# A change to a kernel

A Trainium2 kernel in raw Bass for eight cores. Each change is traced through the code before it is run; then its result is given, and at the end why.

## The inputs

From the reference program:

~~~python
D_MODEL = 1024
BATCH = 4
SEQ = 4096
DEPTH = 1
CTX_LEN = 256
GRID_W = 64
CONV_WIDTH = D_MODEL
CONV_K = 3
RET_HEADS = 8
RET_DV = D_MODEL // RET_HEADS
RET_DK = RET_DV // 2
RET_QK_WIDTH = RET_HEADS * RET_DK
RET_V_WIDTH = RET_HEADS * RET_DV
CHUNK = 128
ROPE_BASE = 10000.0
EPS = 1e-6
IN_WIDTHS = (CONV_WIDTH, CONV_WIDTH, CONV_WIDTH, CONV_WIDTH,
             RET_QK_WIDTH, RET_QK_WIDTH, RET_V_WIDTH, RET_V_WIDTH, D_MODEL, D_MODEL)
SPLIT_POINTS = tuple(int(s) for s in np.cumsum(IN_WIDTHS)[:-1])
IN_WIDTH = int(sum(IN_WIDTHS))
kernel_name = "hybrid_conv_retention_dit_block"
def setup_inputs(seed: int = 0) -> dict:
    key = jax.random.key(seed)
    ks = jax.random.split(key, 20)
    f32 = jnp.float32
    nrm = lambda k, shape, s: jax.random.normal(k, shape, f32) * s
    base_gamma = 1.0 - 2.0 ** (-5.0 - np.arange(RET_HEADS, dtype=np.float32))
    base_logit = jnp.asarray(np.log(base_gamma / (1.0 - base_gamma)), f32)
    decay_logit = base_logit[None, None, :] + nrm(ks[10], (DEPTH, 2, RET_HEADS), 0.1)
    return {
        "x": nrm(ks[0], (BATCH, SEQ, D_MODEL), 1.0),
        "c": nrm(ks[1], (BATCH, D_MODEL), 1.0),
        "ctx": nrm(ks[2], (BATCH, CTX_LEN, D_MODEL), 1.0),
        "c_ctx": nrm(ks[3], (D_MODEL,), 1.0),
        "norm_w": 1.0 + nrm(ks[4], (DEPTH, D_MODEL), 0.02),
        "ada_w": nrm(ks[5], (DEPTH, D_MODEL, 3 * D_MODEL), 0.5 * D_MODEL ** -0.5),
        "ada_b": nrm(ks[6], (DEPTH, 3 * D_MODEL), 0.02),
        "w_in": nrm(ks[7], (DEPTH, D_MODEL, IN_WIDTH), D_MODEL ** -0.5),
        "conv_w": nrm(ks[8], (DEPTH, CONV_K, CONV_WIDTH), CONV_K ** -0.5),
        "conv_b": nrm(ks[9], (DEPTH, CONV_WIDTH), 0.02),
        "decay_logit": decay_logit,
        "gn_w": 1.0 + nrm(ks[11], (DEPTH, RET_V_WIDTH), 0.02),
        "w_a": nrm(ks[12], (DEPTH, CONV_WIDTH, D_MODEL), CONV_WIDTH ** -0.5),
        "w_b": nrm(ks[13], (DEPTH, RET_V_WIDTH, D_MODEL), RET_V_WIDTH ** -0.5),
        "w_out": nrm(ks[14], (DEPTH, D_MODEL, D_MODEL), D_MODEL ** -0.5),
        "final_norm_w": 1.0 + nrm(ks[15], (D_MODEL,), 0.02),
    }
~~~

## The kernel

This version passes the check below. Parts that the changes do not touch are left out, as marked.

~~~python
import contextlib
import numpy as np
import concourse.bass as bass
import concourse.mybir as mybir
from concourse.bass_utils import run_bass_kernel_spmd
F32 = mybir.dt.float32
BF16 = mybir.dt.bfloat16
AF = mybir.ActivationFunctionType
ALU = mybir.AluOpType
D = 1024
SEQ = 4096
HALF = 2048
NCH = 16
EPS = 1e-6
H = 8
O_H, O_BG, O_CG, O_ZA, O_Q, O_K, O_V, O_ZB, O_GA, O_GB = 0, 1024, 2048, 3072, 4096, 4608, 5120, 6144, 7168, 8192
PAIR = [(16 + 2 * p, 17 + 2 * p) for p in range(8)] + [(0, 1)] + [(2 * p, 2 * p + 1) for p in range(7, -1, -1)]
CTX, OWN = 8, 9
def is_ctx(idx):
    return idx == CTX
XC_SLOT = [s % 8 for s in range(16)] + [0, 1] + [2 * (p % 2) + c for p in range(7, -1, -1) for c in range(2)]
XC_PREV = [max([t for t in range(s) if XC_SLOT[t] == XC_SLOT[s]], default=None) for s in range(34)]
XC_LANDED = [16 * XC_SLOT[:s + 1].count(XC_SLOT[s]) for s in range(34)]
ROPE_SLOT = {16 + c: c % 6 for c in range(16)}
for _i, _n in enumerate(n for p in range(7, -1, -1) for n in (2 * p + 1, 2 * p)):
    ROPE_SLOT[_n] = (16 + _i) % 6
ROPE_ORDER = [n for p in range(8) for n in PAIR[p]] + [n for i in range(OWN, OWN + 8) for n in PAIR[i]]
ROPE_PREV, ROPE_LANDED = {}, {}
for _i, _n in enumerate(ROPE_ORDER):
    _same = [m for m in ROPE_ORDER[:_i] if ROPE_SLOT[m] == ROPE_SLOT[_n]]
    ROPE_PREV[_n] = _same[-1] if _same else None
    ROPE_LANDED[_n] = 16 * (len(_same) + 1)
QROPE_LANDED = [16 * ([ROPE_SLOT[m] for m in ROPE_ORDER].count((n + 2) % 3) + n // 3 + 1) for n in range(NCH)]
# ... lines 34 to 42 stand in the diff
        tb = nb - 1
        z = nb if nb < 4 else None
        order = [("gb", tb, 2), ("gb", tb, 3), ("zb", z, 0), ("zb", z, 1), ("zb", z, 2), ("zb", z, 3),
                 ("zb", z, 4), ("zb", z, 5), ("wb", tb, 0), ("gb", tb, 4), ("wb", tb, 1), ("gb", tb, 5),
                 ("wb", tb, 2), ("gb", tb, 6), ("wb", tb, 3), ("gb", tb, 7), ("zb", z, 7), ("zb", z, 6),
                 ("wb", tb, 4), ("wb", tb, 5), ("wb", tb, 6), ("wb", tb, 7), ("gb", z, 0), ("gb", z, 1)]
        for i in range(4):
            plan[4 * nb + i + 1] = [g if g[1] is not None else None for g in order[6 * i:6 * i + 6]]
    plan[4] = [("gb", 0, 2), None, ("gb", 0, 3), None, None, None]
    plan[5][0:2] = [None, None]
    early = {0: [("zb", 0, 2), ("zb", 0, 3), ("zb", 0, 4)], 1: [("zb", 0, 5), ("zb", 0, 6), None],
             2: [("zb", 0, 7), ("gb", 0, 0), None], 3: [("gb", 0, 1), None, None]}
    ring = (5, 3, 4)
    used = [0]
    def bank():
        used[0] += 1
        return ring[(used[0] - 1) % 3]
# ... lines 60 to 69 stand in the diff
            g = [x + (bank(),) if x else None for x in plan[n]]
            fill[n] = [[g[0]], [g[1]], [], [g[2], g[3]], [g[4], g[5]]] if n < NCH - 2 else [[g[0], g[1]], [g[2]], [], [g[3]], [g[4], g[5]]]
        fill[n] = [[g for g in place if g] for place in fill[n]]
    late = [x for n in range(16, 21) for x in plan[n] if x]
    late = [x + (((5, 0) if i < 8 else (3, 0, 5, 4))[i % (2 if i < 8 else 4)],) for i, x in enumerate(late)]
# ... lines 75 to 81 stand in the diff
MIX_AT = {g: i + 1 for i, g in enumerate(MIX)}
OUT_AFTER = {}
for _tb in range(4):
    _end = max(i for i, (t, _) in enumerate(MIX) if t == _tb) + 2
    OUT_AFTER[min(_end, 31)] = _tb
SEMAPHORES = (
    "consts dpn adaf0 adaf1 adaf2 adaf3 wk wq wv wzb wgb wb gate_w wo_w fnw_row gate_row out_a out_b tr0 tr1 tr2 tr3 "
    "xc0 xc1 xc2 xc3 xc4 xc5 xc6 xc7 rope0 rope1 rope2 rope3 rope4 rope5 "
    "slab0 slab1 slab2 slab3 xn0 xn1 xn2 xn3 xn4 xn5 "
    "vec_t mod_mm tok_t okey g_mm ksum_mm ck cv kvc gst k_mm v_mm kv_mm kt_mm q_mm qt_mm sc_mm ret_mm zb_mm gb_mm wb_mm "
    "hcg_mm halo_mm bgza_mm gate_mm ga_mm wa_mm out_mm "
    "tab_a cast_a sq xs aff_a ksum gtmp ck_sb cv_sb F0 v_sb stf kT_sb qdT_a Fst norm sz sig h_sb hh cv0 sza sg esq "
    "tab_d cast_d mod aff_d okey_cs okey_r xmTh gT R0 key_cs key_r R q_cs q_r Fadd PT bn bna var8 mean8 rT b1 mix_b "
    "cgh_z cgh cgh_h c1 conv t1 scR gate wo_s td res y "
    "ms rs kfo gT0 kfc stb kfb qfb Fmul rstd nmr A mix e_part e_ms e_rs"
).split()
def build_program():
    nc = bass.Bass("TRN2", target_bir_lowering=False, dynamic_dma_scratch_size=8192)
    def din(name, shape):
        return nc.dram_tensor(name, list(shape), F32, kind="ExternalInput").ap()
    x_d = din("x", (SEQ, D))
    ctx_d = din("ctx", (256, D))
    vecs_d = din("vecs", (11, D))
    ada_d = din("ada_w", (6, 128, 4096))
    wk_d = din("w_k", (128, 4096))
    wq_d = din("w_q", (128, 4096))
    wv_d = din("w_v", (128, 8192))
    wzb_d = din("w_zb", (128, 8192))
    wgb_d = din("w_gb", (128, 8192))
    wb_d = din("w_b", (128, 8192))
    wo_d = din("w_out", (2, 128, 4096))
    wA_d = din("w_conv", (4, 4, 128, 2048))
    wM_d = din("w_mix", (4, 2, 128, 2048))
    dl_d = din("dl", (1, 16))
    fnw_d = din("fnw", (1, D))
    ident_d = din("ident", (128, 128))
    dpn_d = din("dpn", (128, 512))
    pidx_d = din("pidx", (128, 22))
    rope_d = din("rope", (32, 128, 128))
    out_d = nc.dram_tensor("out", [HALF, D], F32, kind="ExternalOutput").ap()
    es = contextlib.ExitStack()
    with es:
        S = {name: es.enter_context(nc.semaphore(name)) for name in SEMAPHORES}
        PS = [es.enter_context(nc.psum_tensor(f"P{i}", [128, 512], F32)) for i in range(8)]
        def pf(i):
            return PS[i][:, :]
        def pb(i):
            return PS[i][:, :].bitcast(BF16)
        ROPE = 3584
        TMP = ROPE + 3 * 512
        QDT = TMP + 16384
        XMT = TMP + 18432
# ... lines 134 to 139 left out
        WB = WZB + 16384
        WGB = WB + 16384
        EX = WGB + 16384
        END = EX + 8192
        assert END <= 215 * 1024
        REG = []
        for nm, lo, hi in (("cm", 0, TMP), ("tm", TMP, XMT), ("xmt", XMT, VB), ("vb", VB, KT), ("kz", KT, ST), ("st", ST, WQ), ("wt", WQ, EX), ("ex", EX, END)):
            REG.append((lo, hi, es.enter_context(nc.sbuf_tensor(nm, [128, (hi - lo) // 2], BF16))))
        def at(off, shape, dt):
            esz = 2 if dt == BF16 else 4
            n = int(np.prod(shape[1:]))
            lo, hi, mem = next(r for r in REG if r[0] <= off < r[1])
            assert off % 4 == 0 and off + n * esz <= hi, (off, shape)
            ap = mem[:, (off - lo) // 2:(off - lo + n * esz) // 2]
            if dt != BF16:
                ap = ap.bitcast(dt)
            if len(shape) == 3:
                ap = ap.rearrange("p (a b) -> p a b", a=shape[1])
            elif len(shape) == 4:
                ap = ap.rearrange("p (a b c) -> p a b c", a=shape[1], b=shape[2])
            return ap
# ... lines 161 to 194 left out
        ropet = [at(ROPE + i * 512 if i < 3 else QDT + (i - 2) * 512, [128, 128], F32) for i in range(6)]
        kdeco = at(QDT, [128, 16, 8], F32)
        qdT = [at(QDT, [128, 8, 128], BF16), at(EX, [128, 8, 128], BF16)]
        MT = at(TMP, [128, 2, 4, 128], F32)
        RF = at(TMP + 4096, [128, 8, 128], F32)
        kc = at(TMP + 8192, [128, 8, 64], BF16)
        ks = at(TMP + 9216, [128, 8, 64], BF16)
        k_rb = [at(TMP + 10240 + i * 1024 if i < 2 else EX + 6144 + (i - 2) * 1024, [128, 8, 64], BF16) for i in range(4)]
        kfb = [at(TMP + 12288 + i * 2048, [128, 8, 128], BF16) for i in range(2)]
        PT = at(EX + 2048, [128, 2, 4, 128], BF16)
        q_rb = at(TMP + 10240, [128, 8, 64], BF16)
        qfb = at(TMP + 12288, [128, 8, 128], BF16)
        qf_1 = at(EX + 4096, [128, 8, 128], BF16)
        q_r1 = at(EX + 7168, [128, 8, 64], BF16)
        retn = at(TMP + 14336, [128, 1024], BF16)
        xm = [at(XMT + b * 8192, [128, 8, 512], BF16) for b in range(4)]
        vb = at(VB, [128, 16, 1024], BF16)
        kT = at(KT, [128, 16, 4, 128], BF16)
        sig = [at((EX + 4096, EX + 6144, KT, KT + 2048)[i], [128, 512], F32) for i in range(4)]
        sz = at(SZ, [128, 8, 512], F32)
        st = at(ST, [128, 16, 1024], BF16)
        mb = at(ST, [128, 4, 4096], BF16)
        wq = at(WQ, [128, 8, 512], BF16)
        wzb = at(WZB, [128, 8, 1024], BF16)
        wb = at(WB, [128, 8, 1024], BF16)
        wgb = at(WGB, [128, 8, 1024], BF16)
        wv = at(WB, [128, 8, 1024], BF16)
        wk = at(WGB, [128, 8, 512], BF16)
        xs4 = [at(WGB + 8192 + i * 2048, [128, 1024], BF16) for i in range(4)]
        xc = [at((SZ if i < 4 else WZB - 16384) + i * 4096, [128, 1024], F32) for i in range(8)]
        xso = [at(VB + i * 2048, [128, 1024], BF16) for i in range(16)]
        kfo = [at(KT + i * 1024, [128, 512], BF16) for i in range(16)]
        adaf = [at(o, [128, 4096], F32) for o in (ST, ST + 16384, WB, WZB)]
        adas = [at(KT + (i % 2) * 8192, [128, 8, 512], BF16) for i in range(4)] + [at(WB + i * 8192, [128, 8, 512], BF16) for i in range(2)]
        gT = at(ST, [128, 8, 576], BF16)
        ksum = at(ST + 9216, [128, 512], F32)
        gtmp = [at(ST + 11264 + i * 2048, [128, 512], F32) for i in range(2)]
        vtmp = [at(ST + 16384 + i * 2048, [128, 1024], BF16) for i in range(2)]
        vrow = at(WQ, [128, 1024], F32)
        dpn = at(WQ + 4096, [128, 512], F32)
        marg = at(WQ, [128, 8, 128], F32)
        diag = at(WQ + 6144, [128, 128], F32)
        dlb = at(WQ + 6656, [128, 16], F32)
        tmp16 = at(WQ + 6912, [128, 16], F32)
        bufA = at(KT, [128, 8, 2048], BF16)
        slab = [at(VB + i * 4096, [128, 8, 256], BF16) for i in range(8)]
        cgh = [at(WQ + i * 8448, [128, 2050], F32) for i in range(2)]
        h_sb = [at(WQ + 16896 + i * 2048, [128, 512], F32) for i in range(2)]
        c0 = [at(TMP + i * 4096, [128, 1024], F32) for i in range(2)]
        c1 = at(TMP + 8192, [128, 1024], F32)
        sza = [at(TMP + 12288 + i * 2048, [128, 512], F32) for i in range(2)]
        t1 = [at(WGB + i * 4096, [128, 1024], F32) for i in range(2)]
# ... lines 247 to 254 stand in the diff
        def xs(s):
            if s < 16:
                return xso[s]
            return xs4[s - 16 if s < 18 else XC_SLOT[s]]
        def xm_at(idx):
            if idx < CTX:
                return xm[(idx // 2) % 2], 256 * (idx % 2)
            if idx == CTX:
                return xm[1], 0
            a = PAIR[idx][0]
            return xm[a // 4], 128 * (a % 4)
        def lhs(idx, c, k):
            blk, lo = xm_at(idx)
            return blk[:, k, lo + c * 128:lo + (c + 1) * 128]
        def view(tb, c):
            return vb[:, 4 * tb:4 * tb + 4, :].rearrange("p n (i c t) -> p (n i) c t", i=4, c=8)[:, :, c, :]
        def heads(ap, dec):
            return ap, dec.unsqueeze(2).broadcast_to([128, 8, 64])
        KV = (5, 6)
        def tok_banks(idx):
            return (0, 1) if idx <= OWN else (0, 2)
        def pe(e):
            held = {b: () for b in range(8)}
            def mm8(b, lhs_, rhs_, wid=512):
                ins = None
                for k in range(8):
                    ins = e.matmul(pf(b)[:, 0:wid], lhsT=lhs_(k), rhs=rhs_(k), start=(k == 0), stop=(k == 7))
                return ins
            def empty(*banks):
                for b in banks:
                    for name, value in held[b]:
                        e.wait_ge(S[name], value)
            e.wait_ge(S["consts"], 64)
            for k in range(8):
                ins = e.transpose(out=pf(6)[:, k * 16:k * 16 + 11], in_=vrow[0:11, k * 128:(k + 1) * 128], identity=identf[0:11, 0:11])
            ins.then_inc(S["vec_t"], 1)
            held[6] = (("tab_d", 2),)
            for i in range(4):
                e.wait_ge(S["cast_d"], i + 1)
                e.wait_ge(S["cast_a"], i + 1)
                for c4 in range(4):
                    o = (i * 4 + c4) * 2
                    for k in range(8):
                        ins = e.matmul(pf(7)[:, o:o + 2], lhsT=adas[i][:, k, c4 * 128:(c4 + 1) * 128], rhs=scT[:, k, :], start=(k == 0), stop=(k == 7))
# ... lines 299 to 426 left out
            def query_t(n):
                empty(0)
                e.wait_ge(S["qfb"], n + 1)
                for h in range(8):
                    ins = e.transpose(out=pb(0)[:, h * 128:(h + 1) * 128], in_=(qfb if n else qf_1)[:, h, :], identity=identb)
                ins.then_inc(S["qt_mm"], 1)
                held[0] = (("qdT_a", n + 1),)
            def zb(tb, c, b):
                empty(b)
                mm8(b, lambda k: wzb[:, k, c * 128:(c + 1) * 128], lambda k: xm[tb][:, k, :]).then_inc(S["zb_mm"], 1)
                held[b] = (("sz", 8 * tb + c + 1),)
            def gb(tb, c, b):
                if tb == 0 and c == 0:
                    e.wait_ge(S["wgb"], 16)
                empty(b)
                mm8(b, lambda k: wgb[:, k, c * 128:(c + 1) * 128], lambda k: xm[tb][:, k, :]).then_inc(S["gb_mm"], 1)
                held[b] = (("sig", 8 * tb + c + 1),)
            def wb_(tb, c, b):
                if c == 0:
                    e.wait_ge(S["b1"], 8 * tb + 8)
                    if tb == 0:
                        e.wait_ge(S["wb"], 16)
                empty(b)
                mm8(b, lambda k: wb[:, k, c * 128:(c + 1) * 128], lambda k: view(tb, k)).then_inc(S["wb_mm"], 1)
                held[b] = (("mix_b", 8 * tb + c + 1),)
            def fill(groups):
                for kind, tb, c, b in groups:
                    {"zb": zb, "gb": gb, "wb": wb_}[kind](tb, c, b)
            for i in range(8):
                idx = OWN + i
                hi, lo = PAIR[idx][1], PAIR[idx][0]
                modulated(idx)
                keyval(idx, 1)
                if i:
                    kv(hi + 1)
                    key_t(hi + 1)
                if i < 7:
                    tok_t(idx + 1)
                    keyval(idx, 0)
                    kv(hi)
                    key_t(hi)
            e.wait_ge(S["wq"], 16)
            query(0)
            keyval(OWN + 7, 0)
            kv(1)
            key_t(1)
            e.wait_ge(S["wzb"], 16)
            zb(0, 0, 3)
            query_t(0)
            kv(0)
            key_t(0)
# ... lines 478 to 484 stand in the diff
                for h in range(8):
                    par, hp = h % 2, h // 2
                    b0 = 64 * par
                    ins = e.matmul(pf(sp[par])[:, hp * 128:(hp + 1) * 128], lhsT=kT[b0:b0 + 64, n, hp, :], rhs=qdT[n % 2][b0:b0 + 64, h, :],
                                   start=True, stop=True)
                ins.then_inc(S["sc_mm"], 1)
                held[sp[0]] = held[sp[1]] = (("PT", n + 1),)
            def outputs(n):
                rp = RET_PAIR[n]
                e.wait_ge(S["stb"], own(n))
                e.wait_ge(S["Fst"], n + 1)
                e.wait_ge(S["PT"], n + 1)
                for q in range(2):
                    empty(rp[q])
                    for h in range(4 * q, 4 * q + 4):
                        o = pf(rp[q])[:, (h % 4) * 128:(h % 4 + 1) * 128]
                        e.matmul(o, lhsT=PT[:, h % 2, h // 2, :], rhs=vb[:, n, h * 128:(h + 1) * 128], start=True, stop=False)
                        ins = e.matmul(o, lhsT=qdT[n % 2][:, h, :], rhs=st[:, n, h * 128:(h + 1) * 128], start=False, stop=True)
                    ins.then_inc(S["ret_mm"], 1)
                    held[rp[q]] = (("norm", 2 * n + q + 1),)
            def next_queries(n):
                if n + 1 < NCH:
                    query_t(n + 1)
                if n + 2 < NCH:
                    query(n + 2)
            for n in range(NCH):
                scores(n)
                if n:
                    next_queries(n)
                fill(FILL[n][0])
                outputs(n)
                if n == 0:
                    next_queries(n)
                fill(FILL[n][1])
                fill(FILL[n][2])
                fill(FILL[n][3])
                fill(FILL[n][4])
            def hcg(ct, tb):
                s0 = (ct // 2 % 2) * 4
                c2 = (ct % 2) * 128
                i = 4 * ct + tb + (4 * ct if ct else 0)
                pa, pc = cpair(i)
                if tb == 0 and ct % 2 == 0:
                    e.wait_ge(S[f"slab{s0 // 2}"], 32 * (ct // 4 + 1))
# ... lines 529 to 554 left out
            fill(LATE[0:6])
            hcg(0, 1)
            fill(LATE[6:8])
# ... lines 558 to 560 left out
            fill(LATE[8:])
# ... lines 562 to 575 left out
            def ga(i):
# ... lines 577 to 584 left out
                held[b] = (("sg", i + 1),)
            def wa(i):
# ... lines 587 to 591 left out
                for k in range(8):
                    if i == 0 and k in (0, 7):
                        e.wait_ge(S["A"], 13 if k == 0 else 15)
                    if tb == 2 and ct == 0 and k == 7:
                        e.wait_ge(S["A"], 16)
                    ins = e.matmul(pf(b), lhsT=slab[s0][:, k, c2:c2 + 128], rhs=bufA[:, k, tb * 512:(tb + 1) * 512], start=(k == 0), stop=(k == 7))
                ins.then_inc(S["wa_mm"], 1)
                held[b] = (("td", i + 1),)
            def out(jx):
# ... lines 601 to 604 left out
                if jx == 15:
                    for qt, b in enumerate(pp + (4, 5)):
# ... lines 607 to 632 left out
        def act(e):
# ... lines 634 to 747 left out
                    if i < 6:
                        scaled(idx + 2)
                    fstates(hi)
                    key_t(hi)
            values(0)
            fstates(1)
            key_t(1)
            def gate_z(tb, c, b):
                e.wait_ge(S["zb_mm"], 8 * tb + c + 1)
                if tb:
                    e.wait_ge(S["b1"], 8 * (tb - 1) + c + 1)
                e.activation(out=sz[:, c, :], in_=pf(b), func=AF.Silu).then_inc(S["sz"], 1)
            def gate_b(tb, c, b):
                e.wait_ge(S["gb_mm"], 8 * tb + c + 1)
                if 8 * tb + c >= 4:
                    e.wait_ge(S["mix_b"], 8 * tb + c - 3)
                e.activation(out=sig[c % 4], in_=pf(b), func=AF.Tanh, scale=0.5).then_inc(S["sig"], 1)
            def query_t(n):
                e.wait_ge(S["qt_mm"], n + 1)
                e.activation(out=qdT[n % 2], in_=pb(0).rearrange("p (a b) -> p a b", a=8), func=AF.Copy).then_inc(S["qdT_a"], 1)
            def fill(groups):
                for kind, tb, c, b in groups:
                    if kind == "zb":
                        gate_z(tb, c, b)
                    elif kind == "gb":
                        gate_b(tb, c, b)
            gate_z(0, 0, 3)
            query_t(0)
            fstates(0)
            key_t(0)
            gate_z(0, 1, 4)
            def fstate(n):
                if n:
                    e.wait_ge(S["Fadd"], n)
                else:
                    e.wait_ge(S["F0"], 1)
                e.activation(out=st[0:64, n, :], in_=RF[0:64].rearrange("p a b -> p (a b)"), func=AF.Copy).then_inc(S["Fst"], 1)
            def normed(n):
                if n:
                    e.wait_ge(S["rT"], n)
                for q in range(2):
                    e.wait_ge(S["nmr"], 2 * n + q + 1)
                    for h in range(4 * q, 4 * q + 4):
                        ins = e.activation(out=retn[:, h * 128:(h + 1) * 128], in_=pf(RET_PAIR[n][q])[:, (h % 4) * 128:(h % 4 + 1) * 128],
                                           func=AF.Identity, scale=rstd8[:, h:h + 1], bias=nmr8[:, h:h + 1])
# ... lines 793 to 802 stand in the diff
                fill(FILL[n][1])
                fill(FILL[n][2])
                fill(FILL[n][3])
                if n + 1 < NCH:
                    fstate(n + 1)
                else:
                    normed(15)
                fill(FILL[n][4])
            def hcopy(ct, tb):
                i = 4 * ct + tb
                e.wait_ge(S["hcg_mm"], i + 1)
                if i >= 2:
                    e.wait_ge(S["cgh"], i - 1)
                e.activation(out=h_sb[tb % 2], in_=pf(cpair(i + (4 * ct if ct else 0))[0]), func=AF.Copy).then_inc(S["h_sb"], 1)
            def halo(ct):
                e.wait_ge(S["halo_mm"], ct + 1)
                if ct:
                    e.wait_ge(S["cgh_h"], ct)
                e.activation(out=hh[:, 0:2], in_=pf(1)[:, 0:2], func=AF.Copy).then_inc(S["hh"], 1)
            hcopy(0, 0)
            fill(LATE[0:6])
            hcopy(0, 1)
            fill(LATE[6:8])
            hcopy(0, 2)
            hcopy(0, 3)
            halo(0)
            fill(LATE[8:])
            for ct in range(8):
                if ct:
                    for tb in range(4):
                        hcopy(ct, tb)
                    halo(ct)
                for hf in range(2):
                    e.wait_ge(S["cgh_h"], ct + 1)
                    if ct:
                        e.wait_ge(S["A"], 2 * ct - 1 + hf)
                    e.activation(out=c0[hf], in_=cgh[ct % 2][:, hf * 1024 + 1:hf * 1024 + 1025], func=AF.Identity,
                                 scale=vT[:, ct, 4:5], bias=vT[:, ct, 6:7]).then_inc(S["cv0"], 1)
                for tb in range(4):
                    i = 4 * ct + tb
                    e.wait_ge(S["bgza_mm"], i + 1)
                    if i >= 2:
                        e.wait_ge(S["t1"], i - 1)
# ... lines 846 to 853 stand in the diff
            def squares_out(jx):
                r, q = jx % 6, jx % 4
                if jx == 15:
                    e.wait_ge(S["esq"], 15)
                    for qt in range(4):
                        o = qt * 256
                        e.wait_ge(S["res"], 31 + qt)
                        e.activation(out=sqd[:, o:o + 256], in_=xn[r][:, o:o + 256], func=AF.Square, accum_out=ssq[:, qt:qt + 1]).then_inc(S["esq"], 1)
                    return
                e.wait_ge(S["res"], 2 * jx + 2)
                if jx:
                    e.wait_ge(S["esq"], jx)
                if jx >= 4:
                    e.wait_ge(S["e_ms"], jx - 3)
                e.activation(out=sqd, in_=xn[r], func=AF.Square, accum_out=ssb[q]).then_inc(S["esq"], 1)
            ga(0)
            ga(1)
            for i in range(32):
                if i + 2 < 32:
                    ga(i + 2)
                if i in OUT_AFTER:
                    for j in range(4):
                        squares_out(4 * OUT_AFTER[i] + j)
        def dve(e):
            e.wait_ge(S["consts"], 64)
            e.tensor_copy(out=identb, in_=identf).then_inc(S["tab_d"], 1)
            e.wait_ge(S["vec_t"], 1)
            e.tensor_copy(out=vT[:, :, 0:11], in_=pf(6)[:, 0:128].rearrange("p (a b) -> p a b", a=8)[:, :, 0:11]).then_inc(S["tab_d"], 1)
            e.memset(neghalf, -0.5)
            e.memset(onesb, 1.0).then_inc(S["tab_d"], 1)
            e.wait_ge(S["tab_a"], 2)
            f, b = nlg[:, 0:8], nlg[:, 8:16]
            for dst, src, col in ((kdec[:, 0:8], f, 1), (kdec[:, 8:16], b, 0), (qdec[:, 0:8], f, 2), (qdec[:, 8:16], b, 3),
                                  (kdecc[0][:, 0:8], f, 4), (kdecc[0][:, 8:16], b, 0), (kdecc[1][:, 0:8], f, 1), (kdecc[1][:, 8:16], b, 5)):
                e.tensor_scalar(out=dst, in0=src, scalar1=pidx[:, col:col + 1], scalar2=None, op0=ALU.mult)
            for c in range(16):
                e.tensor_scalar(out=kdeco[:, c, :], in0=b, scalar1=pidx[:, 6 + c:7 + c], scalar2=None, op0=ALU.mult)
            e.tensor_scalar(out=d2048, in0=b, scalar1=2048.0, scalar2=None, op0=ALU.mult)
            e.tensor_scalar(out=dch, in0=nlg, scalar1=128.0, scalar2=None, op0=ALU.mult).then_inc(S["tab_d"], 1)
            e.wait_ge(S["tab_a"], 3)
            e.tensor_scalar(out=qdec, in0=qdec, scalar1=0.125, scalar2=None, op0=ALU.mult).then_inc(S["tab_d"], 1)
            def cast(i):
                e.wait_ge(S[f"adaf{i}"], 16)
                if i >= 2:
# ... lines 898 to 902 left out
            for h in range(8):
                ins = e.tensor_scalar(out=marg[:, h, :], in0=dpn[:, 0:128], scalar1=nlg[:, h:h + 1], scalar2=None, op0=ALU.mult)
            ins.then_inc(S["tab_d"], 1)
            e.wait_ge(S["tab_d"], 6)
            for h in range(8):
                ins = e.scalar_tensor_tensor(out=marg[:, h, :], in0=dpn[:, 128:256], scalar=nlg[:, 8 + h:9 + h], in1=marg[:, h, :], op0=ALU.mult, op1=ALU.add)
            ins.then_inc(S["tab_d"], 1)
            e.wait_ge(S["tab_d"], 7)
            for h in range(8):
                iv, col = (dpn[:, 256:384], nlg[:, h:h + 1]) if h % 2 == 0 else (dpn[:, 384:512], nlg[:, 8 + h:9 + h])
                ins = e.scalar_tensor_tensor(out=marg[:, h, :], in0=iv, scalar=col, in1=marg[:, h, :], op0=ALU.mult, op1=ALU.subtract)
# ... lines 914 to 917 left out
            for h in range(8):
                ins = e.tensor_tensor(out=MT[:, h % 2, h // 2, :], in0=marg[:, h, :], in1=diag, op=ALU.mult)
# ... lines 920 to 930 left out
            e.tensor_tensor(out=Amod, in0=Amod, in1=vT[:, :, 2:3].broadcast_to([128, 8, 2]), op=ALU.mult).then_inc(S["mod"], 1)
            def affine(idx):
# ... lines 933 to 938 left out
                for k in range(4):
                    ins = e.tensor_scalar(out=blk[:, k, lo:lo + 256], in0=src[:, k * 256:(k + 1) * 256], scalar1=Amod[:, k, r:r + 1],
                                          scalar2=modT[:, k, r:r + 1], op0=ALU.mult, op1=ALU.add)
                ins.then_inc(S["aff_d"], 1)
            def rotate(b, slot):
                src = pf(b).rearrange("p (h t f) -> p h t f", h=8, t=2)
                tab = ropet[slot]
                e.tensor_tensor(out=kc, in0=pf(b).rearrange("p (h f) -> p h f", h=8), in1=tab[:, 0:64].unsqueeze(1).broadcast_to([128, 8, 64]), op=ALU.mult)
                e.tensor_tensor(out=ks[:, :, 0:32], in0=src[:, :, 1, :], in1=tab[:, 64:96].unsqueeze(1).broadcast_to([128, 8, 32]), op=ALU.mult)
                return e.tensor_tensor(out=ks[:, :, 32:64], in0=src[:, :, 0, :], in1=tab[:, 96:128].unsqueeze(1).broadcast_to([128, 8, 32]), op=ALU.mult)
# ... lines 949 to 967 left out
            def gsum(k, b):
# ... lines 969 to 972 left out
                e.scalar_tensor_tensor(out=gT[:, k, 64:576], in0=pf(b), scalar=Amod[:, k, 0:1], in1=gtmp[k % 2], op0=ALU.mult, op1=ALU.add).then_inc(S["gT"], 1)
# ... lines 974 to 984 left out
            for q in range(2):
                ins = e.tensor_tensor(out=RF[64:128, q * 4:(q + 1) * 4, :], in0=pf(6 + q)[64:128, :].rearrange("p (a b) -> p a b", a=4),
                                      in1=d2048[64:128, q * 4:(q + 1) * 4].unsqueeze(2).broadcast_to([64, 4, 128]), op=ALU.mult)
# ... lines 988 to 1009 left out
            def rstates(n):
# ... lines 1011 to 1016 left out
                for q in range(2):
                    if q and n < 15:
                        e.wait_ge(S["stf"], 2 * (14 - n) + 1)
                    for h in range(4 * q, 4 * q + 4):
                        ins = e.scalar_tensor_tensor(out=RF[64:128, h, :], in0=RF[64:128, h, :], scalar=dch[64:128, 8 + h:9 + h],
                                                     in1=pf(KV[q])[64:128, (h % 4) * 128:(h % 4 + 1) * 128], op0=ALU.mult, op1=ALU.add)
# ... lines 1023 to 1046 left out
                key(hi)
                if i:
                    rstates(hi + 1)
                if i < 7:
                    affine(idx + 1)
                    key(lo)
                    rstates(hi)
            query(0)
            key(0)
            rstates(1)
            query(1)
            def branch(tb, c, b):
                e.wait_ge(S["wb_mm"], 8 * tb + c + 1)
                e.scalar_tensor_tensor(out=mb[:, tb, c * 512:(c + 1) * 512], in0=sig[c % 4], scalar=1.0, in1=pf(b), op0=ALU.add, op1=ALU.mult).then_inc(S["mix_b"], 1)
            def fill(groups):
                for kind, tb, c, b in groups:
                    if kind == "wb":
                        branch(tb, c, b)
            def gated(tb):
                for m in range(4):
                    e.wait_ge(S[f"tr{m}"], 256 * (tb + 1))
                e.wait_ge(S["sz"], 8 * tb + 8)
                for c in range(8):
                    e.scalar_tensor_tensor(out=view(tb, c), in0=view(tb, c), scalar=vT[:, c, 7:8], in1=sz[:, c, :].rearrange("p (a b) -> p a b", a=16),
                                           op0=ALU.mult, op1=ALU.mult).then_inc(S["b1"], 1)
            def factors(n):
                for q in range(2):
                    hs = slice(4 * q, 4 * q + 4)
                    e.wait_ge(S["ret_mm"], 2 * n + q + 1)
                    for h in range(4 * q, 4 * q + 4):
                        ins = e.bn_stats(out=bst[:, h, :], in_=pf(RET_PAIR[n][q])[:, (h % 4) * 128:(h % 4 + 1) * 128])
                    ins.then_inc(S["bn"], 1)
                    e.wait_ge(S["bn"], 2 * n + q + 1)
                    for h in range(4 * q, 4 * q + 4):
                        ins = e.bn_aggr(out=bmv[:, h, :], in_=bst[:, h, :])
                    ins.then_inc(S["bna"], 1)
                    e.wait_ge(S["bna"], 2 * n + q + 1)
                    if n:
                        e.wait_ge(S["norm"], 2 * n - 1 + q)
                    e.tensor_scalar(out=rstd8[:, hs], in0=bmv[:, hs, 1], scalar1=EPS, scalar2=None, op0=ALU.add).then_inc(S["var8"], 1)
                    e.tensor_scalar(out=nmr8[:, hs], in0=bmv[:, hs, 0], scalar1=-1.0, scalar2=None, op0=ALU.mult).then_inc(S["mean8"], 1)
            def blocks_t(n):
                e.wait_ge(S["norm"], 2 * n + 2)
                e.transpose(out=st[:, n, :], in_=retn.rearrange("p (c j f) -> p j c f", c=8, j=4)).then_inc(S["rT"], 1)
# ... lines 1091 to 1104 stand in the diff
                fill(FILL[n][2])
                if n + 1 < NCH:
                    e.wait_ge(S["Fmul"], n + 1)
                    e.wait_ge(S["stf"], 2 * (14 - n) + 2)
                    e.tensor_tensor(out=RF[0:64].rearrange("p a b -> p (a b)"), in0=RF[0:64].rearrange("p a b -> p (a b)"), in1=st[0:64, n + 1, :],
                                    op=ALU.add).then_inc(S["Fadd"], 1)
                if n > 4 and n % 4 == 1:
                    gated(n // 4 - 1)
                fill(FILL[n][3])
                fill(FILL[n][4])
            for i in range(2):
                ins = e.memset(cgh[i][:, 0:1], 0.0)
            ins.then_inc(S["cgh_z"], 1)
            def hmul(ct, tb):
                i = 4 * ct + tb
                e.wait_ge(S["h_sb"], i + 1)
                e.tensor_tensor(out=cgh[ct % 2][:, 1 + tb * 512:1 + (tb + 1) * 512], in0=pf(cpair(i + (4 * ct if ct else 0))[1]), in1=h_sb[tb % 2],
                                op=ALU.mult).then_inc(S["cgh"], 1)
            def halo(ct):
                e.wait_ge(S["hh"], ct + 1)
                e.tensor_tensor(out=cgh[ct % 2][:, 2049:2050], in0=pf(1)[:, 2:3], in1=hh[:, 0:1], op=ALU.mult).then_inc(S["cgh_h"], 1)
            hmul(0, 0)
            blocks_t(15)
            fill(LATE[0:6])
            hmul(0, 1)
            fill(LATE[6:8])
            gated(3)
            hmul(0, 2)
            hmul(0, 3)
            halo(0)
            fill(LATE[8:])
            e.tensor_copy(out=scR, in_=scT[:, :, 0:1].broadcast_to([128, 8, 128])).then_inc(S["scR"], 1)
            for ct in range(8):
                if ct:
                    for tb in range(4):
                        hmul(ct, tb)
                    halo(ct)
                for hf in range(2):
                    T0 = hf * 1024
                    e.wait_ge(S["cv0"], 2 * ct + hf + 1)
                    if hf == 0:
                        e.wait_ge(S["cgh_h"], ct + 1)
                    if ct or hf:
                        e.wait_ge(S["conv"], 2 * ct + hf)
                    e.scalar_tensor_tensor(out=c1, in0=cgh[ct % 2][:, T0:T0 + 1024], scalar=vT[:, ct, 3:4], in1=c0[hf], op0=ALU.mult, op1=ALU.add).then_inc(S["c1"], 1)
                    e.wait_ge(S["c1"], 2 * ct + hf + 1)
                    e.scalar_tensor_tensor(out=c0[hf], in0=cgh[ct % 2][:, T0 + 2:T0 + 1026], scalar=vT[:, ct, 5:6], in1=c1, op0=ALU.mult, op1=ALU.add).then_inc(S["conv"], 1)
                for tb in range(4):
                    hf = tb // 2
                    e.wait_ge(S["sza"], 4 * ct + tb + 1)
                    if ct and tb % 2 == 0:
                        e.wait_ge(S["A"], 2 * ct - 1 + hf)
                    e.tensor_tensor(out=t1[hf][:, (tb % 2) * 512:(tb % 2 + 1) * 512], in0=pf(cpair(8 * ct + 4 + tb)[0]), in1=sza[tb % 2], op=ALU.mult).then_inc(S["t1"], 1)
# ... lines 1158 to 1162 left out
                if ct in (5, 6):
# ... lines 1164 to 1166 left out
                    e.scalar_tensor_tensor(out=wo[hv], in0=wo[hv], scalar=0.5, in1=gxb[:, hv * 512:(hv + 1) * 512].unsqueeze(1).broadcast_to([128, 8, 512]),
                                           op0=ALU.mult, op1=ALU.mult).then_inc(S["wo_s"], 1)
            def mixed(i):
                e.wait_ge(S["sg"], i + 1)
# ... lines 1171 to 1173 left out
                e.scalar_tensor_tensor(out=td[i % 2], in0=sg[i % 3], scalar=1.0, in1=pf(2 + i % 2), op0=ALU.add, op1=ALU.mult).then_inc(S["td"], 1)
            def residual(jx):
                r = jx % 6
                e.wait_ge(S[f"xn{r}"], 16 * (2 * (jx // 6) + 1))
                if jx == 15:
                    for qt, b in enumerate((6, 7, 4, 5)):
# ... lines 1180 to 1187 left out
            def final(jx):
                r, q = jx % 6, jx % 4
                e.wait_ge(S["e_rs"], jx + 1)
                for lo, hi in ((0, 512), (512, 1024)) if jx == 15 else ((0, 1024),):
                    e.scalar_tensor_tensor(out=xn[r][:, lo:hi], in0=xn[r][:, lo:hi], scalar=rsb[q], in1=fnwb[:, lo:hi], op0=ALU.mult, op1=ALU.mult).then_inc(S["y"], 1)
# ... lines 1193 to 1203 left out
        def pool(e):
# ... lines 1205 to 1208 left out
            def rms(idx):
                for s in (2 * idx, 2 * idx + 1):
                    i = XC_SLOT[s]
                    e.wait_ge(S["sq"], s + 1)
                    e.tensor_scalar(out=msb[i], in0=ssb[i], scalar1=1.0 / D, scalar2=EPS, op0=ALU.mult, op1=ALU.add).then_inc(S["ms"], 1)
# ... lines 1214 to 1217 left out
            def okey(c):
                e.wait_ge(S["okey_r"], c + 1)
                e.tensor_tensor(out=kfo[c].rearrange("p (h f) -> p h f", h=8), in0=k_rb[c % 2], in1=heads(None, kdeco[:, c, :])[1], op=ALU.mult).then_inc(S["kfo"], 1)
# ... lines 1221 to 1233 left out
            def decayed(dst, src, dec):
                e.tensor_tensor(out=dst[:, :, 0:64], in0=src, in1=heads(None, dec[:, 0:8])[1], op=ALU.mult)
                return e.tensor_tensor(out=dst[:, :, 64:128], in0=src, in1=heads(None, dec[:, 8:16])[1], op=ALU.mult)
# ... lines 1237 to 1282 left out
            weights("wb", wb, wb_d)
# ... lines 1284 to 1287 left out
            for n in range(NCH):
                if n + 1 < NCH:
# ... lines 1290 to 1294 left out
                    e.tensor_tensor(out=RF[0:64], in0=RF[0:64], in1=dch[0:64, 0:8].unsqueeze(2).broadcast_to([64, 8, 128]), op=ALU.mult).then_inc(S["Fmul"], 1)
                    e.wait_ge(S["Fmul"], n + 1)
                if 0 < n < NCH - 2:
                    query(n + 2)
                for q in range(2):
# ... lines 1300 to 1304 left out
                    e.tensor_tensor(out=nmr8[:, hs], in0=nmr8[:, hs], in1=rstd8[:, hs], op=ALU.mult).then_inc(S["nmr"], 1)
# ... lines 1306 to 1315 left out
            for ct in range(8):
                for hf in range(2):
                    e.wait_ge(S["conv"], 2 * ct + hf + 1)
                    e.wait_ge(S["t1"], 4 * ct + 2 * hf + 2)
                    e.tensor_tensor(out=bufA[:, ct, hf * 1024:(hf + 1) * 1024], in0=c0[hf], in1=t1[hf], op=ALU.mult).then_inc(S["A"], 1)
# ... lines 1321 to 1329 left out
            def mixed(i):
                tb, ct = MIX[i]
                m = mb[:, tb, ct * 512:(ct + 1) * 512]
                e.wait_ge(S["td"], i + 1)
                e.tensor_tensor(out=m, in0=m, in1=td[i % 2], op=ALU.add).then_inc(S["mix"], 1)
            def factor(jx):
                q = jx % 4
                if jx == 15:
# ... lines 1338 to 1344 left out
                    e.tensor_scalar(out=t, in0=t, scalar1=1.0 / D, scalar2=EPS, op0=ALU.mult, op1=ALU.add).then_inc(S["e_part"], 1)
                    e.wait_ge(S["esq"], 19)
                    e.wait_ge(S["e_part"], 3)
                    e.tensor_scalar(out=msb[q], in0=ssq[:, 3:4], scalar1=1.0 / D, scalar2=t, op0=ALU.mult, op1=ALU.add).then_inc(S["e_ms"], 1)
                else:
                    e.wait_ge(S["esq"], jx + 1)
                    e.tensor_scalar(out=msb[q], in0=ssb[q], scalar1=1.0 / D, scalar2=EPS, op0=ALU.mult, op1=ALU.add).then_inc(S["e_ms"], 1)
# ... lines 1352 to 1360 left out
        def sp(e):
# ... lines 1362 to 1368 left out
            def rows(idx):
                for c, n in enumerate(PAIR[idx]):
# ... lines 1371 to 1425 left out
            for n in range(NCH):
                if n + 2 < NCH:
# ... lines 1428 to 1455 left out
            for half, name in enumerate(("out_a", "out_b")):
# ... lines 1457 to 1465 left out
        def _(e):
            sp(e)
# ... lines 1468 to 1521 left out
    for core in range(8):
# ... lines 1523 to 1536 left out
    for core in range(8):
# ... lines 1538 to 1550 left out
~~~

## The check

Each version is built for the chip and then run in the instruction-level simulator with its race detector on. The run must end, and the outputs must be finite and agree with the reference within bounds. A version can fail by a data race, a semaphore race, a deadlock, NaN or inf, wrong values, a read of memory that it has not written, or a refusal by the build. The simulator fills memory that was never written with NaN and refuses most reads of bytes that still belong to an earlier tile.

## Change 1, to the kernel above

~~~diff
--- before.py
+++ after.py
@@ -34,9 +34,8 @@
 def own(n):
     return NCH - n
 G_ORDER = [0, 1, 2, 4, 3, 5, 6, 7]
-PAIRS = [(1, 2), (3, 4), (6, 7)]
-SC_PAIR = [PAIRS[2 * n % 3] if n < 4 else PAIRS[0] for n in range(NCH)]
-RET_PAIR = [PAIRS[(2 * n + 1) % 3] if n < 4 else PAIRS[2] for n in range(NCH)]
+SC_PAIR = (1, 2)
+RET_PAIR = [(3, 4) if n in (0, 2) else (6, 7) for n in range(NCH)]
 def fillers():
     plan = {}
     for nb in range(1, 5):
@@ -60,10 +59,10 @@
     fill, qbank = {}, {0: 2, 1: 7}
     for n in range(NCH):
         if n < 4:
-            qbank[n + 2] = 5
-            b = PAIRS[(2 * n + 2) % 3]
-            e = [g + ((b[0], 5 if n else b[1], b[0])[i],) if g else None for i, g in enumerate(early[n])]
-            fill[n] = [[e[0]], [], [e[1]], [], []] if n else [[e[0], e[1]], [], [], [], [e[2]]]
+            qbank[n + 2] = 5 if n else 7
+            banks = (5, RET_PAIR[n - 1][0]) if n else (6, 5, 6)
+            e = [g + (banks[i],) for i, g in enumerate(early[n]) if g]
+            fill[n] = [[], e[0:1], e[1:], [], []] if n else [e[0:2], [], [], [], e[2:]]
         else:
             if n < NCH - 2:
                 qbank[n + 2] = bank()
@@ -75,7 +74,7 @@
     return fill, qbank, late
 FILL, QBANK, LATE = fillers()
 def cpair(i):
-    p = (3, 1)[i] if i < 2 else 2 + 2 * (i % 3)
+    p = (1, 3)[i] if i < 2 else 2 + 2 * (i % 3)
     return p, p + 1
 MIX = [(tb, ct) for tb in (0, 1) for ct in range(4)] + [(0, ct) for ct in range(4, 8)]
 MIX += [(1, ct) for ct in range(4, 8)] + [(tb, ct) for tb in (2, 3) for ct in range(8)]
@@ -247,8 +246,8 @@
         gxb = at(WGB + 8192, [128, 1024], F32)
         fnwb = at(WGB + 12288, [128, 1024], F32)
         scR = at(WQ + 20992, [128, 8, 128], BF16)
-        sg = [at(TMP + i * 2048, [128, 512], F32) for i in range(3)]
-        td = [at(TMP + 6144 + i * 2048, [128, 512], F32) for i in range(2)]
+        sg = [at(EX + i * 2048, [128, 512], F32) for i in range(3)]
+        td = [at((EX + 6144, QDT)[i], [128, 512], F32) for i in range(2)]
         wo = [at(WB + i * 8192, [128, 8, 512], BF16) for i in range(2)]
         xn = [at(WQ + i * 4096, [128, 1024], F32) for i in range(6)]
         sqd = at(TMP + 12288, [128, 1024], F32)
@@ -478,7 +477,7 @@
             query(1)
             zb(0, 1, 4)
             def scores(n):
-                sp = SC_PAIR[n]
+                sp = SC_PAIR
                 e.wait_ge(S["qdT_a"], n + 1)
                 e.wait_ge(S["kT_sb"], own(n))
                 empty(*sp)
@@ -793,10 +792,12 @@
                     ins.then_inc(S["norm"], 1)
             fstate(0)
             for n in range(NCH):
+                if 0 < n < 4:
+                    query_t(n + 1)
                 if n:
                     normed(n - 1)
-                    if n + 1 < NCH:
-                        query_t(n + 1)
+                if 4 <= n < NCH - 1:
+                    query_t(n + 1)
                 fill(FILL[n][0])
                 if n == 0:
                     query_t(1)
@@ -846,8 +847,6 @@
                     e.activation(out=sza[tb % 2], in_=pf(cpair(8 * ct + 4 + tb)[1]), func=AF.Silu).then_inc(S["sza"], 1)
             def ga(i):
                 e.wait_ge(S["ga_mm"], i + 1)
-                if i == 0:
-                    e.wait_ge(S["A"], 16)
                 if i >= 3:
                     e.wait_ge(S["td"], i - 2)
                 e.activation(out=sg[i % 3], in_=pf(4 + i % 2), func=AF.Tanh, scale=0.5).then_inc(S["sg"], 1)
@@ -1091,14 +1090,14 @@
             for n in range(NCH):
                 e.wait_ge(S["sc_mm"], n + 1)
                 for par in range(2):
-                    ins = e.tensor_tensor(out=PT[:, par], in0=pf(SC_PAIR[n][par]).rearrange("p (a b) -> p a b", a=4), in1=MT[:, par], op=ALU.mult)
+                    ins = e.tensor_tensor(out=PT[:, par], in0=pf(SC_PAIR[par]).rearrange("p (a b) -> p a b", a=4), in1=MT[:, par], op=ALU.mult)
                 ins.then_inc(S["PT"], 1)
                 if 0 < n < NCH - 2:
                     query(n + 2)
                 fill(FILL[n][0])
+                factors(n)
                 if n:
                     blocks_t(n - 1)
-                factors(n)
                 if n == 0:
                     query(2)
                 fill(FILL[n][1])
~~~

### Trace

1. Hunks in order.
 - `SC_PAIR` becomes the constant (1, 2). `RET_PAIR` becomes (3,4) for n = 0, 2 and (6,7) otherwise. `PAIRS` is gone.
 - `fillers`: new banks and places for the early groups of n < 4; `qbank[2]` goes from 5 to 7.
 - `cpair(0)` and `cpair(1)` are swapped.
 - `sg` moves to EX..EX+6144, and `td` to EX+6144 and QDT.
 - PE `scores` uses the constant pair.
 - ACT runs `query_t(n+1)` before `normed(n-1)` for n = 1..3.
 - ACT `ga(0)` loses the wait `A` >= 16.
 - DVE takes its score banks from `SC_PAIR[par]` and runs `factors(n)` before `blocks_t(n-1)`.

2. The fill tables by hand.
 - n=0: banks (6,5,6), places [[zb2@6, zb3@5],[],[],[],[zb4@6]].
 - n=1: (5, RET_PAIR[0][0]=3), giving zb5@5 in place 1 and zb6@3 in place 2; qbank[3]=5.
 - n=2: (5,6), giving zb7@5 and gb0@6; qbank[4]=5.
 - n=3: gb1@5; qbank[5]=5.
 - n=4: `bank()` starts at 5 for query 6, then gb2@3 and gb3@4.
 No group is lost. The order zb 2..7, gb 0, 1, 2 still matches counts such as `8 * tb + c + 1`.

3. PE trip 0. Are banks 5 and 6 free for zb3 and zb2? Both are `KV` banks, last filled by kv(0). ACT runs `fstates(0)` before `gate_z(0, 1, 4)` and fill 0, so their reader does not sit behind PE's new group. The `held` entry set in `kv` is in left-out lines; `empty(b)` uses whatever stands there, and bank 5 was next taken by query(2) under the earlier table as well.
 outputs(0) takes 3 and 4, held by `sz` 1 and 2, both gated before fill 0.
 query(2)@7 follows query(1)@7, whose DVE rotation precedes PT(0).
 zb4@6 waits for `sz` 3, which ACT gives in fill 0.

4. Trip 1. scores(1) needs banks 1, 2: `PT` 1. query(3)@5 needs zb3's `sz` 4, given in ACT trip 0.
 outputs(1) at (6,7) needs `sz` 5 and query(2)'s rotation. `sz` 5 comes from ACT fill 4 of trip 0, after `fstate(1)`, which waits `Fadd` 1. DVE gives that after query(2), already issued by PE in `next_queries(0)`. No circle.
 zb5@5 waits query(3)'s rotation; DVE runs it straight after PT(1), before `factors(1)`. zb6@3 waits `norm` 1, from ACT trip 1.

5. Does ACT's new order in trips 1..3 circle? At n=1 `query_t(2)` waits `qt_mm` 3, which PE issues after scores(1) and before outputs(1). It needs `qfb` 3, from query 2, whose DVE part ran in trip 0. Pool's body for it is left out, but nothing printed puts normed(0) before it.
 Then `normed(0)` needs `nmr` 1 and 2, from Pool's trip 0. `factors(1)` waits `norm` 1 and 2, which follow.
 Is qdT[0] overwritten too early? PE's third query transpose stands behind outputs(0), the last reader. The Trainium skill says matmuls complete in program order, so `qt_mm` 3 covers it.

6. Trips 2 to 4.
 - n=2: query(4)@5 waits `sz` 6; outputs(2) waits `sz` 7 on bank 3 and `norm` 2 on bank 4, all from ACT trip 1. gb0@6 waits `norm` 3, from normed(1) in ACT trip 2, ahead of the gate.
 - n=3: query(5)@5 waits `sz` 8; outputs(3) at (6,7) waits `sig` 1 and `norm` 4, both ACT trip 2. gb1@5 waits query 5's rotation.
 - n=4: query(6)@5 waits `sig` 2; gb2@3 waits `norm` 5, from normed(2) in trip 3. outputs(4) waits `norm` 7 and 8, from normed(3), the first act of ACT trip 4. That call waits `rT` 3, given by blocks_t(2) in DVE trip 3.
 Every bank change passes a counted `held` value, so no two engines meet on one bank.

7. DVE's swapped order. `normed(n)` waits `rT` n, that is blocks_t(n-1), in DVE trip n after `factors(n)`. `factors(n)` needs ret_mm 2n+2 and `norm` 2n, that is normed(n-1), which needs `rT` n-1 from trip n-1. The chain only goes backwards. Middle trip n=9: factors(9) waits `norm` 17 and 18; normed(8) waits `rT` 8, given in trip 8.
 `retn` cannot be overwritten early because `rT` still guards it. rstd8 and nmr8 are still guarded by `norm`. At n=5 `gated(0)` needs blocks_t(3), from trip 4. wb0 at n=6 finds `b1` 8 already given.
 Last trip: blocks_t(15) stays after hmul(0,0), and `normed(15)` needs `rT` 15 from DVE trip 15.

8. `cpair`. hcg(0,0) now uses 1 and 2, held by `PT` 16. hcg(0,1) uses 3 and 4, whose holders are gates or branches of trips up to 15. LATE[0:8] uses only 5 and 0, so it does not disturb them. hcg(0,2) uses (6,7), held by `norm` 31 and 32; hcg(0,3) uses (2,3). `halo` reads bank 1, now earlier held by hcg(0,0). PE's lines there are left out, while ACT and DVE both name `cpair`, so all readers follow the swap.

9. `sg` and `td` in their new place. EX holds, among others, qdT[1], PT, sig[0] (EX+4096) and sig[1] (EX+6144). QDT to XMT is 2048 bytes, exactly one `td`.
 sg[0] and sg[1] overwrite qdT[1] and PT, last read by outputs(15). ACT waits `ga_mm`, later on PE's in-order stream.
 sg[2] overwrites sig[0], read by DVE's `branch`. Before that ACT waited on `cgh_h` 2 and later, which DVE gives after `fill(LATE[8:])`.
 td[0] overwrites sig[1], last read by DVE's `branch`. td[1] overwrites qdT[0] and the rope slots, which DVE's rotations read. DVE has waited `sg`, hence `ga_mm` and ACT's earlier waits on `cgh_h`, which DVE gives after those reads.
 Sizes fit `at()`'s assert: EX+8192 = END, QDT+2048 = XMT. Whether left-out buffers also lie there cannot be seen, although the printed ones fill EX.

10. The removed `A` wait. It kept sg and td off c0 and c1 in TMP, of which Pool reads c0 for `A`. What else hung on it? `sqd` at TMP+12288 covers `sza`, read by DVE for `t1`; ACT waits `res`, later on DVE's queue. `wa` has its own waits, `A` 13, 15 and, for tb 2, 16. sg reuse still waits `td` i-2. Nothing printed is left uncovered.

11. Weighing. No cycle, bank conflict or unguarded overwrite was found. The riskiest access is sg[2] over sig[0] without the `A` wait, closed by `e.wait_ge(S["cgh_h"], ct + 1)`; next comes outputs(1) on 6 and 7, closed on 6 by `held[b] = (("sz", 8 * tb + c + 1),)` and on 7 by the wait for query(2)'s rotation. The remaining doubt lies in left-out lines. The forecast is a pass.

Verdict before the run: it passes the check (chance of passing: 87 in 100).

### Result

The version failed with a data race.

~~~text
PsumBankConflict: PSUM bank conflict (core 0): PE WRITE(P5) and the earlier Activation READ(P5) both use PSUM bank 5, partitions 0-31, and nothing orders them: the earlier instruction is Activation instruction #462 and engine PE is only synchronized with Activation instructions through #461.
Prior Instruction I-7027 : ACT Activation out=[dt.float32@kz_set+7168:[[8192, 128], [1, 512]]] in=[dt.float32@P5_set:[[512, 128], [1, 512]], 0, 1, 0] func=ActivationFunctionType.Silu  update:S[sz]++1
Current Instruction I-3806 :  PE Matmult out=[dt.float32@P5_set:[[512, 128], [1, 512]]] in=[dt.bfloat16@vb_set+8192:[[16384, 128], [256, 16], [1, 32]], dt.bfloat16@wt_set+12800:[[28672, 128], [1, 128]]] start_tensor_calc=True stop_tensor_calc=False tile_size=(128, 128) tile_position=(0, 0) 
~~~

## Trying a fix

PE's write of P5 reads `wt_set+12800` and `vb_set+8192`: group wb(2,4), `LATE[0]`. ACT #462 writes `kz_set+7168`, `sz` column 6: zb(3,6), the last group of trip 15. The ring gives zb(3,7) bank 4 and zb(3,6) bank 5. `order` lists zb 7 before zb 6, so ACT's gates raise `sz` to 31 for column 7 and 32 for column 6, while `held` stores `8 * tb + c + 1` = 31 for bank 5. That orders PE only through #461. Formerly hcg(0,0) on banks 3 and 4 likely waited for `sz` 32 first; the `cpair` swap to 1 and 2 removed that. Issue order and count must agree, unless another wait covers the reader. Listing column 6 first mends both columns, blocks 1 to 3 and the three engines' tables at once, and keeps the swap.

~~~diff
--- before.py
+++ after.py
@@ -44,5 +44,5 @@
         order = [("gb", tb, 2), ("gb", tb, 3), ("zb", z, 0), ("zb", z, 1), ("zb", z, 2), ("zb", z, 3),
                  ("zb", z, 4), ("zb", z, 5), ("wb", tb, 0), ("gb", tb, 4), ("wb", tb, 1), ("gb", tb, 5),
-                 ("wb", tb, 2), ("gb", tb, 6), ("wb", tb, 3), ("gb", tb, 7), ("zb", z, 7), ("zb", z, 6),
+                 ("wb", tb, 2), ("gb", tb, 6), ("wb", tb, 3), ("gb", tb, 7), ("zb", z, 6), ("zb", z, 7),
                  ("wb", tb, 4), ("wb", tb, 5), ("wb", tb, 6), ("wb", tb, 7), ("gb", z, 0), ("gb", z, 1)]
         for i in range(4):
~~~

With column 6 first, zb(3,7) takes bank 5 and `held` stores `sz` 32, exactly its own gate, so wb(2,4) waits for its reader. Bank 4 stores 31, exact for column 6. All `zb_mm` and `b1` counts also match their groups, totals and space stay, and no backward wait appears. The remaining risk is a left-out wait that leaned on the old order, or another fault hidden later in the tail, such as the moved `sg` and `td`. Chance of passing: 88 in 100.

The patched version passed the check.

The run confirms that with column 6 gated first no conflict remains and nothing hidden shows; it was not made on a chip. The patch cures the fault: each `sz` count now names its own gate, and PE waits for the read of bank 5. It gives up no part of the change. The `order` line serves blocks 1 to 3, so no other place needs mending. That hcg(0,0) waited on bank 4 before the change rests on its left-out body.

## Why change 1 failed

A count held for a bank must not be reached before the bank's own reader is done, unless another wait covers that read. `held[b] = (("sz", 8 * tb + c + 1),)` computes it from the channel, which is right only where gates run in ascending channel order. Before the change, a wait for the whole block's gates, on the neighbouring bank, likely stood before the first late group.

A chip could be harmed: the Trainium skill's PSUM page states that a TensorE write and a ScalarE read of one bank and quadrant at the same time collide, and that the reader mostly gets wrong data (not run).

The trace in hindsight. No step visited `("zb", z, 7), ("zb", z, 6)`. Step 2 checked `8 * tb + c + 1` only for the early groups, whose channels do ascend. Step 6 then generalised: "Every bank change passes a counted `held` value, so no two engines meet on one bank." It assumed that a value reached means the right gate has finished, and it stopped at trip 4.

Step 8 came to the very place: "LATE[0:8] uses only 5 and 0, so it does not disturb them." It asked only about the new `cpair` banks, not what the swap took away from bank 5. Running the ring on to n = 15 would have shown the reuse, and comparing each count with ACT's gate order would have shown it one short. With `cpair(0)` moved off bank 4, the full wait likely falls to hcg(0,1), which comes after `fill(LATE[0:6])`.

Step 11 repeats the error: it found no bank conflict, ranked two other accesses as the riskiest, and put the remaining doubt in left-out lines, although the order, the `held` count and the ring that decide this fault are printed. The patched version changes only that order.

To carry over. When a change moves which banks a group takes, check each remaining `held` count against the order in which the reader really increments that semaphore, through the last trip. A group issued out of channel order may have been safe only through another bank's wait.
